# A change to a kernel

A Trainium2 kernel in raw Bass. Each change is traced through the code before it is run; then its result is given, and at the end why.

## The inputs

From the reference program:

~~~python
D_MODEL = 1024
BATCH = 1
SEQ = 512
DEPTH = 1
CHUNK = 64
MEM_LEN = 256
MIX_DIM = D_MODEL
GLA_HEADS = 4
GLA_DV = MIX_DIM // 2 // GLA_HEADS
GLA_DK = GLA_DV // 2
GLA_GATE_RANK = 16
GLA_TAU = 16.0
SB_HEADS = 8
SB_HD = MIX_DIM // 2 // SB_HEADS
SB_BLOCK = 128
MEM_HEADS = 4
MEM_HD = D_MODEL // MEM_HEADS
N_EXPERTS = 32
TOP_K = 4
D_EXPERT = D_MODEL
SWIGLU_LIMIT = 7.0
SWIGLU_ALPHA = 1.702
EXPERT_BLOCK = 128
EPS = 1e-5
Q_G = GLA_HEADS * GLA_DK
V_G = GLA_HEADS * GLA_DV
SB_W = SB_HEADS * SB_HD
IN_SPLITS = (Q_G, Q_G, V_G, GLA_GATE_RANK, V_G, SB_W, SB_W, SB_W)
IN_DIM = sum(IN_SPLITS)
IN_OFFSETS = tuple(int(v) for v in np.cumsum(IN_SPLITS)[:-1])
kernel_name = "hybrid_gla_stickbreak_moe_block"
_drawn_inputs = setup_inputs
def setup_inputs(seed: int = 0) -> dict:
    key = jax.random.key(seed)
    ks = jax.random.split(key, 24)
    def nrm(k, shape, scale):
        return jax.random.normal(k, shape, jnp.float32) * scale
    def gain(k, shape):
        return 1.0 + 0.05 * jax.random.normal(k, shape, jnp.float32)
    L = DEPTH
    return {
        'x': nrm(ks[0], (BATCH, SEQ, D_MODEL), 1.0),
        'mem': nrm(ks[1], (BATCH, MEM_LEN, D_MODEL), 1.0),
        'g_mix': gain(ks[2], (L, D_MODEL)),
        'w_in': nrm(ks[3], (L, D_MODEL, IN_DIM), D_MODEL ** -0.5),
        'w_gla_gate': nrm(ks[4], (L, GLA_GATE_RANK, Q_G), GLA_GATE_RANK ** -0.5),
        'b_gla_gate': nrm(ks[5], (L, Q_G), 0.5),
        'g_gla_head': gain(ks[6], (L, GLA_DV)),
        'w_out': nrm(ks[7], (L, MIX_DIM, D_MODEL), MIX_DIM ** -0.5),
        'g_mem_q': gain(ks[8], (L, D_MODEL)),
        'g_mem_kv': gain(ks[9], (L, D_MODEL)),
        'w_mq': nrm(ks[10], (L, D_MODEL, MEM_HEADS * MEM_HD), D_MODEL ** -0.5),
        'w_mk': nrm(ks[11], (L, D_MODEL, MEM_HEADS * MEM_HD), D_MODEL ** -0.5),
        'w_mv': nrm(ks[12], (L, D_MODEL, MEM_HEADS * MEM_HD), D_MODEL ** -0.5),
        'w_mo': nrm(ks[13], (L, MEM_HEADS * MEM_HD, D_MODEL), (MEM_HEADS * MEM_HD) ** -0.5),
        'g_ffn': gain(ks[14], (L, D_MODEL)),
        'w_router': nrm(ks[15], (L, D_MODEL, N_EXPERTS), D_MODEL ** -0.5),
        'b_router': nrm(ks[16], (L, N_EXPERTS), 0.01),
        'w_gu': nrm(ks[17], (L, N_EXPERTS, D_MODEL, 2 * D_EXPERT), D_MODEL ** -0.5),
        'b_gu': nrm(ks[18], (L, N_EXPERTS, 2 * D_EXPERT), 0.02),
        'w_down': nrm(ks[19], (L, N_EXPERTS, D_EXPERT, D_MODEL), D_EXPERT ** -0.5),
        'b_down': nrm(ks[20], (L, N_EXPERTS, D_MODEL), 0.02),
        'g_final': gain(ks[21], (D_MODEL,)),
    }
def setup_inputs(seed=0):
    import zlib
    import numpy as np
    out = dict(_drawn_inputs(seed))
    spreads = {}
    factors = {'b_gu': 5.846, 'b_down': 6.682}
    for name, (base, spread) in spreads.items():
        noise = np.random.default_rng([zlib.crc32(name.encode()), seed]).standard_normal(out[name].shape)
        drawn = base * np.exp(spread * noise) if base else spread * noise
        out[name] = __import__('jax').numpy.asarray(drawn.astype(out[name].dtype))
    for name, factor in factors.items():
        out[name] = (out[name] * factor).astype(out[name].dtype)
    return out
~~~

## The kernel

This version passes the check below. Parts that the changes do not touch are left out, as marked.

~~~python
from contextlib import ExitStack
import numpy as np
import concourse.bass as bass
from concourse import mybir
F32 = mybir.dt.float32
F32R = mybir.dt.float32r
I32 = mybir.dt.int32
U32 = mybir.dt.uint32
ALU = mybir.AluOpType
ACT = mybir.ActivationFunctionType
AX = mybir.AxisListType
P = 128
T = 512
TT = T // P
D = 1024
KT = D // P
# ... lines 17 to 27 left out
CS = 64
CX = 32
CP = CS + CX
STATIC = 2
BIG = 16
BASE_PAIRS = (E - STATIC) // 2
# ... lines 34 to 36 left out
MAX_PAIRS = (MAX_ITEMS - STATIC) // 2
# ... lines 38 to 44 left out
        self.names, self.bank, self.taker, self.before = [], {}, {}, {}
        self.last, self.next = {}, 0
# ... lines 47 to 49 left out
        self.before[name] = self.last.get(b)
        self.last[b] = name
# ... lines 52 to 76 left out
FINAL = [(0, 0, D), (1, 0, D), (2, 0, D), (3, 0, 512), (3, 512, D)]
def plan_banks():
# ... lines 79 to 105 left out
        for half in range(2):
# ... lines 107 to 118 left out
    for step in ROUTE:
        for part in step[3:] + (step[:3],):
# ... lines 121 to 123 left out
            elif part[0] != "tb":
# ... lines 125 to 131 left out
def build(nc, x, mem, g_mix, w_in, w_gla_gate, b_gla_gate, g_gla_head, w_out, g_mem_q, g_mem_kv,
          w_mq, w_mk, w_mv, w_mo, g_ffn, w_router, b_router, w_gu, b_gu, w_down, b_down, g_final, out):
    plan = plan_banks()
    rows_dram = nc.dram_tensor("rows_scratch", [T, D], F32).ap()
    acc_dram = nc.dram_tensor("acc_scratch", [T + PADS, D], F32).ap()
    with ExitStack() as ctx:
        def sb(name, shape, dt=F32):
            return ctx.enter_context(nc.sbuf_tensor(name, shape, dt))
        def sem(name):
            return ctx.enter_context(nc.semaphore(name))
# ... lines 142 to 145 left out
        X = sb("X", [P, TT, D])
# ... lines 147 to 167 left out
        before = sb("before", [P, P])
# ... lines 169 to 199 left out
        mem_junk = STb[:, 0:D]
# ... lines 201 to 276 left out
        xs = [fl[:, KT * CP * n:KT * CP * (n + 1)].rearrange("p (k c) -> p k c", k=KT) for n in range(2)]
        over_rhs = fl[:, 2 * KT * CP:2 * KT * CP + 16 * 3 * MORE].rearrange("p (n c) -> p n c", n=16)
# ... lines 279 to 283 left out
        no_sums = VGb[:, 0:D]
        sums_at_end = [gu_half for s in (4, 5) for gu_half in (ring[:, s, 0:D], ring[:, s, 2 * D:3 * D])]
# ... lines 286 to 302 left out
        psum = ctx.enter_context(nc.psum_tensor("psum", [P, 8, 512], F32))
        def bank(name):
            return psum[:, plan.bank[name], :]
# ... lines 306 to 341 left out
        s_gzln = sem("gate_log_ready")
        s_loga = sem("log_decay_ready")
        s_kd = sem("decayed_keys_ready")
        s_rgexp = sem("silu_exp_ready")
        s_rgd = sem("silu_gate_ready")
        s_ogr = sem("gla_rstd_ready")
        s_og = sem("gla_rows_ready")
        s_memn = sem("mem_rows_normed")
        s_smax = sem("score_max_ready")
        s_prob = sem("probs_normalized")
        s_rowsout = sem("rows_stored")
        s_accinit = sem("extra_sums_zeroed")
        s_zero = sem("zero_rows_built")
        s_turned = sem("gates_turned")
        s_tout = sem("turned_gates_copied")
        s_x2b = sem("residual_with_bias_ready")
        s_negv = sem("top_value_negated")
        s_gexp = sem("gate_exp_ready")
        s_picks = sem("picks_ready")
        s_gatee = sem("gates_by_expert_ready")
        s_upto = sem("pick_counts_summed")
        s_onehot = sem("tile_pick_onehots_ready")
        s_wrt = sem("router_gain_applied")
        s_r3 = sem("ffn_rstd_ready")
        s_first = sem("first_items_ready")
        s_over = sem("overflow_onehots_ready")
        s_overt = sem("overflow_table_filled")
        s_items = sem("items_ready")
        s_overdone = sem("overflow_rows_in_table")
# ... lines 371 to 377 stand in the diff
        s_srow = sem("item_gate_lin_rows_ready")
        s_sgt = sem("item_gate_rows_transposed")
        s_slt = sem("item_lin_rows_transposed")
        s_sgmin = sem("item_gate_clamped")
        s_ltt = sem("item_lin_transposes_taken")
        s_ssig = sem("item_gate_sigmoid_ready")
        s_sact = sem("item_act_ready")
        s_yhi = sem("item_y_hi_ready")
        s_ylo = sem("item_y_lo_ready")
        s_oh = sem("item_slot_tokens_ready")
        s_yrow = sem("extra_y_rows_ready")
        s_rsc = sem("token_tile_spread")
        s_radd = sem("token_tile_added")
        s_sidx = sem("scatter_index_ready")
        s_scat = sem("extra_rows_added")
        s_mstep = sem("item_dve_step")
        s_toki = sem("token_numbers_built")
        s_lastp = sem("last_item_rows_spread")
        s_xfin = sem("last_item_rows_added")
        s_fss = sem("final_square_sum_ready")
        s_fout = sem("final_rows_ready")
        s_out = sem("output_stored")
        class Chain:
            def __init__(self, engine, semaphore):
                self.engine, self.sem, self.n = engine, semaphore, 0
            def inc(self, ins):
                self.n += 1
                ins.then_inc(self.sem, 1)
# ... lines 406 to 458 left out
        def gu_w(c):
            return ring[:, GU_SLOT[c], :].rearrange("p (k c) -> p k c", k=2)
# ... lines 461 to 464 left out
        def last_down_w(c):
            return gu_w(c)[:, :, D:2 * D]
        def gu_rows(e, c):
            return w_gu[0, e, 256 * c:256 * c + 256, :].rearrange("(k p) c -> p k c", p=P)
        def down_rows(e, c):
            return w_down[0, e, 256 * c:256 * c + 256, :].rearrange("(k p) c -> p k c", p=P)
        block = ctx.enter_context(nc.Block())
        @block.sync
        def _(sp):
            for i in range(TT):
                sp.dma_start(X[:, i, :], x[0, i * P:(i + 1) * P, :]).then_inc(s_x[i], 16)
            for n, (s, src, after) in enumerate(LOADS):
                if n == X_AGAIN:
                    for i in range(TT):
                        wait_filled(sp, ("rg", 3))
                        sp.dma_start(X[:, i, :], x[0, i * P:(i + 1) * P, :]).then_inc(s_x[i], 16)
                if after is not None:
                    wait_filled(sp, after)
                if n == 0:
                    sp.dma_start(slot(s)[:, 0:4, :], src[:, 0:4, :]).then_inc(s_qhalf, 16)
                    sp.dma_start(slot(s)[:, 4:8, :], src[:, 4:8, :]).then_inc(s_w[s], 16)
                    sp.dma_start(w_glr[:, :, :], cols(w_in, GLR, 16)).then_inc(s_small, 16)
                    sp.dma_start(w_gate[0:16, :], w_gla_gate[0, :, :]).then_inc(s_small, 16)
                    sp.dma_start(w_gate[16:32, :], w_gla_gate[0, :, :]).then_inc(s_small, 16)
                    sp.dma_start(w_gate[32:33, :], b_gla_gate[0:1, :]).then_inc(s_small, 16)
                    continue
                sp.dma_start(slot(s), src).then_inc(s_w[s], 16)
                if n == 2:
# ... lines 493 to 500 stand in the diff
            for i in range(TT):
# ... lines 502 to 508 stand in the diff
            for c in range(2):
                wait_filled(sp, SLOT_FREED[c // 2])
                load_down(0, c)
            sp.wait_ge(s_xrow, 16)
            wait_filled(sp, SLOT_FREED[1])
            for c in range(2, 4):
# ... lines 515 to 531 stand in the diff
                    load_down(e, c)
            with sp.Fori(1, pairs + 1) as i:
                load_item_gu(2 * i, item(2 * i))
                load_item_down(2 * i - 1, item(2 * i - 1))
                load_item_gu(2 * i + 1, item(2 * i + 1))
                load_item_down(2 * i, item(2 * i))
            d = item(2 * pairs + 1)
            for c in range(4):
                if c == 2:
# ... lines 541 to 548 stand in the diff
            sp.wait_ge(s_out, 16 * len(FINAL))
        @block.tensor
        def _(pe):
            mm = nc.tensor.matmul
            def begin(name):
                b = plan.before[name]
                if b is not None:
                    wait_emptied(pe, b)
                return bank(name)
            def done(last):
                last.then_inc(s_full, 1)
            def contract_split(dst, lhs, rhs, order=range(KT), before_k=lambda n, k: None, last=True):
                for n, k in enumerate(order):
                    before_k(n, k)
                    for j, (a, b) in enumerate(((0, 0), (0, 1), (1, 0))):
                        ins = mm(dst, lhsT=lhs(a, k), rhs=rhs(b, k), start=n == 0 and j == 0,
                                 stop=n == KT - 1 and j == 2)
                return ins
            def wait_split(name):
                pe.wait_ge(s_chi, split_count(name, 1))
                pe.wait_ge(s_clo, split_count(name, 1))
            pe.wait_ge(s_const, 1)
            pe.wait_ge(s_gain, 64)
            b = begin(("gcols",))
            done(nc.tensor.transpose(b[:, 0:4 * KT], gain_rows, ident[0:4 * KT, 0:4 * KT]))
            def transpose_rows(stage, src, count, tiles_first):
                def transpose(k, i):
                    return nc.tensor.transpose(bank((stage, k))[:, i * P:(i + 1) * P],
                                               src[:, i, k * P:(k + 1) * P], ident[:, :])
# ... lines 578 to 598 left out
            def q_term(j, k, lo_w, lo_x):
                return mm(bank(("qs", j)), lhsT=chunk_part("q", lo_w)[:, k, j * P:(j + 1) * P],
# ... lines 601 to 641 left out
            def fill(g):
# ... lines 643 to 647 left out
                elif kind == "kg":
                    done(contract_split(b[:, 0:256], rows(g[1]), chunk_cols("qg", 256, 256)))
                elif kind in ("vg", "rg"):
                    wait_split(kind)
                    done(contract_split(b, rows(g[1]), chunk_cols(kind, 0, 512)))
                elif kind == "glrT":
                    pe.wait_ge(s_alo, 1)
                    for k in range(KT):
                        for lo in range(2):
                            last = mm(b[0:32, :], lhsT=w_glr_r[:, k, :], rhs=all_rows(lo, k),
                                      start=k == 0 and lo == 0, stop=k == KT - 1 and lo == 1)
                    done(last)
                elif kind == "gz":
                    wait_emptied(pe, ("glrT",))
                    for u in range(2):
                        i = 2 * g[1] + u
                        last = mm(b[:, u * 256:(u + 1) * 256], lhsT=glrT[0:33, i * P:(i + 1) * P],
                                  rhs=w_gate[0:33, :], start=True, stop=True)
                    done(last)
                elif kind == "gs":
                    pe.wait_ge(s_loga, 1)
                    for u in range(2):
                        i = 2 * g[1] + u
                        last = mm(b[:, u * 256:(u + 1) * 256], lhsT=chunk_after[:, :], rhs=log_a[:, i, :],
                                  start=True, stop=True)
                    done(last)
                elif kind == "gend":
                    for j in range(2):
                        for i in range(TT):
                            last = mm(b[:, j * 8 + 2 * i:j * 8 + 2 * i + 2],
# ... lines 678 to 680 left out
                elif kind == "U":
# ... lines 682 to 685 left out
                    for ci, c in enumerate((4 * (u // 2) + u % 2, 4 * (u // 2) + u % 2 + 2)):
                        r = (c % 2) * 64
                        for h in range(4):
                            o = ci * 256 + (h // 2) * P
                            last = mm(b[(h % 2) * 64:(h % 2) * 64 + 64, o:o + P],
# ... lines 691 to 693 left out
                elif kind == "O":
# ... lines 695 to 697 left out
                    for u in range(2):
                        for half in range(2):
                            c = 2 * (2 * tp + u) + half
                            for hh in range(2):
                                o = (u * 2 + hh) * P
                                last = mm(b[half * 64:half * 64 + 64, o:o + P],
# ... lines 704 to 707 left out
                elif kind == "gT":
# ... lines 709 to 712 left out
            def sb_seg(h, i, skip=0):
                bk, col, _ = SB_SEG[i]
                n = T - (i + skip) * P
                return psum[:, 3 * (h % 2) + bk, col + skip * P:col + skip * P + n]
            def sb_scores(p):
                for i in range(TT):
                    for u in range(2):
                        r = 64 * u
                        last = mm(sb_seg(u, i), lhsT=ksT[r:r + 64, p, i * P:(i + 1) * P],
# ... lines 722 to 724 left out
            def sb_suffix(h):
                pe.wait_ge(s_sblo, h + 1)
                for part in (sb_hi[h % 2], sb_lo[h % 2]):
                    for i in range(TT):
                        for i2 in range(i, TT):
                            o = SB_SEG[i2][2]
                            last = mm(sb_seg(h, i, i2 - i), lhsT=(neg_tri_r if i2 == i else neg_ones_r)[:, :],
# ... lines 732 to 734 left out
            def sb_out(p):
                b = begin(("av", p))
                pe.wait_ge(s_sbam, 2 * p + 2)
                for i in range(TT):
                    o = SB_SEG[i][2]
                    for u in range(2):
                        r, c = 64 * u, (2 * p + u) * 64
                        last = mm(b[r:r + 64, i * P:T], lhsT=vs[:, i, c:c + 64],
# ... lines 743 to 765 left out
            def out_part(i, f, first, last):
                for j, (a, b) in enumerate(((0, 0), (0, 1), (1, 0))):
                    ins = mm(bank(("y1", i, 0)), lhsT=(MIX_lo if a else H_hi)[:, f, i * P:(i + 1) * P],
# ... lines 769 to 838 left out
            for hp in range(2):
                for i in range(TT):
                    b = begin(("sc", i, hp))
                    for u in range(2):
                        h = 2 * hp + u
                        for dt in range(2):
                            last = mm(b[:, u * 256:(u + 1) * 256], lhsT=qmT[:, 2 * h + dt, i * P:(i + 1) * P],
# ... lines 846 to 849 left out
            for stage, h in ATTEND:
# ... lines 851 to 858 left out
                else:
                    for mt in range(MT_):
                        wait_emptied(pe, ("pT", h, mt))
                    for dt in range(2):
                        b = begin(("oc", h, dt))
                        for mt in range(MT_):
                            o = h * 256 + dt * P
                            last = mm(b, lhsT=vm[:, mt, o:o + P], rhs=probsT[:, h, mt, :],
                                      start=mt == 0, stop=mt == 1)
                        done(last)
            def keep_clock(n):
                for _ in range(n):
                    mm(psum[:, 2, 0:P], lhsT=ones[:, :], rhs=ident[:, :], start=True, stop=True)
# ... lines 872 to 879 left out
            def route_logits(i):
# ... lines 881 to 883 left out
                for u in range(2):
                    wait_emptied(pe, ("h3", i, u))
                    for k in range(4 * u, 4 * u + 4):
                        last = mm(b[:, 0:E], lhsT=h3T[i % 2][:, k, :], rhs=w_rt[:, k, :], start=k == 0,
                                  stop=k == KT - 1)
                done(last)
            def route_ranks(i):
                b = begin(("rk", i))
                if i > 0:
                    pe.wait_ge(s_upto, i)
                    mm(b[:, 0:E], lhsT=ones[:, :], rhs=picks_upto[:, i - 1, :], start=True, stop=False)
# ... lines 895 to 898 left out
                done(mm(b[:, 0:E], lhsT=before[:, :], rhs=picks[:, i, :], start=i == 0, stop=True))
            def route_table(i):
# ... lines 901 to 904 left out
                for k in range(K):
                    last = mm(b[0:C, 0:2 * E], lhsT=in_slot[i][:, k, :], rhs=pick_rhs[:, K * i + k, 0:2 * E],
# ... lines 907 to 909 left out
            def route_gates():
                b = begin(("tgate",))
                for i in range(TT):
# ... lines 913 to 915 left out
                    for k in range(K):
                        last = mm(b[0:C, 0:E], lhsT=in_slot[i][:, k, :], rhs=pick_rhs[:, K * i + k, 2 * E:3 * E],
                                  start=i == 0 and k == 0, stop=i == TT - 1 and k == K - 1)
                done(last)
            def route(step):
# ... lines 921 to 929 left out
                elif step[0] == "h3":
                    route_transpose(i)
                elif step[0] == "lg":
                    route_logits(i)
                elif step[0] == "rk":
# ... lines 935 to 941 left out
            done(mm(b[:, 0:E], lhsT=ones[:, :], rhs=picks_upto[:, TT - 1, :], start=True, stop=True))
            route_gates()
            def turn_gates():
                for i in range(TT):
                    last = mm(psum[P - E:P, R[1], i * P:(i + 1) * P], lhsT=gate_e[:, i, :], rhs=ident[:, :],
                              start=True, stop=True)
                last.then_inc(s_turned, 1)
            SET = ((3, 4, 5), (0, 1, 2))
            Y = 5
            R = (6, 7)
            LAST_BANKS = ((0, 1), (3, 4), (6, 7), (5, 2))
            LAST_Y = 2
            def x_transpose(t, b, big):
                n = C if big else CS
                per = 4 if big else KT
                for k in range(KT):
                    last = nc.tensor.transpose(psum[:, SET[b][k // per], (k % per) * n:(k % per + 1) * n],
                                               x_rows[0:n, k * P:(k + 1) * P], ident[0:n, 0:n])
                last.then_inc(s_xt, 1)
            def no_wait():
                pass
            def spread_half(i, half, bank, stop=True):
                for term, y in enumerate((y_hi, y_lo)):
                    last = mm(psum[:, bank, :], lhsT=slot_tok[:, half, i * P:(i + 1) * P], rhs=y[:, half, :],
                              start=term == 0, stop=stop and term == 1)
                return last
            def spread_tile(i, stop=True):
                for half in range(2):
                    last = spread_half(i, half, R[half], stop)
                return last
            def spread_bias(i):
                for half in range(2):
                    last = mm(psum[:, R[half], :], lhsT=bias_gates[:, i * P:(i + 1) * P],
                              rhs=bias_rhs[:, half * 512:half * 512 + 512], start=False, stop=True)
                return last
            def spread(i, bias):
                last = spread_tile(i, stop=not bias)
# ... lines 979 to 1002 stand in the diff
                for c in range(4):
                    def before_last():
                        if not spreads:
                            return
                        if c == 0 and big:
                            pe.wait_ge(s_yrow, extras)
                        if c == 1:
                            pe.wait_ge(s_oh, t - 1)
                            pe.wait_ge(s_ylo, t - 1)
                            if bias:
                                pe.wait_ge(s_bd, 16)
                                pe.wait_ge(s_tout, 1)
                        if c >= 1:
                            pe.wait_ge(s_radd, 2 * t - 6 + c)
                    if c == 3:
                        if not isinstance(t, int) or t > 0:
# ... lines 1019 to 1034 stand in the diff
                pe.wait_ge(s_srow, t + 1)
                for u in range(2):
                    for p in range(4):
                        o = u * 512 + p * P
                        last = nc.tensor.transpose(psum[:, SET[b][u], p * P:(p + 1) * P], gl_rows[b][:, o:o + P],
                                                   ident[:, :])
                    if u == 0 and big:
                        for p in range(4):
                            o = 1024 + p * P
                            last = nc.tensor.transpose(psum[:, SET[b][2], p * P:(p + 1) * P], gl_rows[b][:, o:o + P],
                                                       ident[:, :])
                    last.then_inc((s_sgt, s_slt)[u], 1)
            def down_main(b, c, w, to=Y, before_half=no_wait):
                act_m = gate_t[b][:, 0:512].rearrange("p (b h c) -> p b h c", b=4, h=2)
                for k2 in range(2):
                    f = 2 * c + k2
                    if k2 == 1:
                        before_half()
                    for half in range(2):
                        h = (half if b == 0 else 1 - half) * CS
                        last = mm(psum[h:h + CS, to, :], lhsT=act_m[:, f % 4, f // 4, :],
                                  rhs=w[:, k2, half * 512:half * 512 + 512], start=f == 0, stop=f == KT - 1)
                return last
            def down_extra(b, c, to):
                act_x = gate_t[b][:, 512:768].rearrange("p (b h c) -> p b h c", b=4, h=2)
                for k2 in range(2):
                    f = 2 * c + k2
                    for q in range(4):
                        last = mm(psum[CX * q:CX * q + CX, to, 0:256], lhsT=act_x[:, f % 4, f // 4, :],
                                  rhs=down_w(c)[:, k2, q * 256:q * 256 + 256], start=f == 0, stop=f == KT - 1)
                return last
            def down(t, b, big, extra_to=SET[1][2], spreads=False):
# ... lines 1067 to 1069 left out
                for c in range(4):
                    pe.wait_ge(s_m[c], 16 * t + 16)
                    before_half = tile_free if c == 0 else no_wait
                    if not big:
                        last = down_main(b, c, down_w(c), Y, before_half)
                    elif c % 2 == 0:
# ... lines 1076 to 1093 left out
            for n in range(16):
                h = n % 2 * CS
                last = mm(psum[h:h + CS, SET[0][1], 0:3 * MORE], lhsT=over_slot[:, n, 0:CS], rhs=over_rhs[:, n, :],
# ... lines 1097 to 1103 left out
            pairs = pe.value_load(pairs_less_1_i[0:1, 0:1], min_val=BASE_PAIRS - 1, max_val=MAX_PAIRS - 1) + 1
# ... lines 1105 to 1111 left out
                pe.wait_ge(s_ylo, t - 1)
                down(t - 1, 1, True)
                rows_transpose(t, 0, False)
                gate_lin(t + 1, 1, True, spreads=True, extras=i + 1)
                x_transpose(t + 2, 0, False)
                pe.wait_ge(s_ylo, t)
                down(t, 0, False, spreads=True)
                rows_transpose(t + 1, 1, True)
            with pe.Fori(1, pairs) as i:
                pair(i)
            t = small(pairs)
            x_transpose(t + 1, 1, False)
            pe.wait_ge(s_ylo, t - 1)
            pe.wait_ge(s_radd, 2 * t - 3)
            down(t - 1, 1, True)
            turn_gates()
            rows_transpose(t, 0, False)
            gate_lin(t + 1, 1, False, more=False, spreads=True, bias=True)
            pe.wait_ge(s_ylo, t)
            def tile_free():
                pe.wait_ge(s_radd, 2 * t)
            for c in range(4):
                if c == 2:
                    rows_transpose(t + 1, 1, False)
                pe.wait_ge(s_m[c], 16 * t + 16)
                down_main(0, c, down_w(c), Y, tile_free if c == 0 else no_wait).then_inc(s_dused, 1)
                if c == 0:
                    spread(3, True)
            pe.wait_ge(s_sact, t + 2)
# ... lines 1141 to 1147 stand in the diff
                mm(psum[:, 0, 0:P], lhsT=ones[:, :], rhs=ident[:, :], start=True, stop=True)
            for n, (i, half) in enumerate(LAST_ORDER):
                if n == 0:
                    pe.wait_ge(s_ylo, t + 2)
                if n == 2:
                    pe.wait_ge(s_ylo, t + 3)
                spread_half(i, half, LAST_BANKS[i][half]).then_inc(s_lastp, 1)
        @block.scalar
        def _(act):
            ch = Chain(act, s_act)
            go = nc.scalar.activation
            nc.scalar.preload_act_table_set("natural_log_exp_and_others")
            for n, g in enumerate((g_mix, g_mem_q, g_mem_kv, g_ffn)):
                act.dma_start(gain_rows[n * KT:(n + 1) * KT, :],
                              g[0, :].rearrange("(k p) -> k p", p=P)).then_inc(s_gain, 16)
            def took(name, ins):
                assert plan.taker[name] == "act"
                ch_took[0] += 1
                assert plan.emptied(name) == ch_took[0], name
                ins.then_inc(s_act_took, 1)
            ch_took = [0]
            def power_half(dst, src, n):
                ch.link(go(dst, src, ACT.Ln, bias=eps_col[:, :], scale=1.0 / n))
                return go(dst, dst, ACT.Exp, scale=-0.5)
            def norm_rows(base, col):
                for i in range(TT):
                    base(i)
                    ch.link(go(xn[:, i, :], X[:, i, :], ACT.Square, accum_out=ssq[:, col + i:col + i + 1]))
                    ch.link(power_half(rstd[:, col + i:col + i + 1], ssq[:, col + i:col + i + 1], D))
# ... lines 1177 to 1179 left out
            for i in range(TT):
                act.wait_ge(s_x[i], 16)
                ch.link(go(xn[:, i, :], X[:, i, :], ACT.Square, accum_out=ssq[:, i:i + 1]))
                power_half(rstd[:, i:i + 1], ssq[:, i:i + 1], D).then_inc(s_r0, 1)
# ... lines 1184 to 1224 left out
            def fill(g):
# ... lines 1226 to 1230 left out
                elif kind == "vg":
                    took(g, go(vg[:, g[1], :], b, ACT.Copy))
                elif kind == "gs":
                    took(g, go(kd[:, 2 * g[1]:2 * g[1] + 2, :].rearrange("p i c -> p (i c)"), b, ACT.Exp))
                elif kind == "gend":
# ... lines 1236 to 1261 left out
            def sb_log(h):
# ... lines 1263 to 1265 left out
                ch.inc(go(w[:, 0:512], psum[:, b0, :], ACT.Abs))
                ch.link(go(w[:, 512:SB_COLS].rearrange("p (a b) -> p a b", a=2),
                           psum[:, b0 + 1:b0 + 3, 0:384], ACT.Abs))
# ... lines 1269 to 1273 left out
            def sb_exp(h):
# ... lines 1275 to 1277 left out
                ch.inc(go(w[:, 0:512], psum[:, b0, :], ACT.Exp))
                go(w[:, 512:SB_COLS].rearrange("p (a b) -> p a b", a=2), psum[:, b0 + 1:b0 + 3, 0:384],
# ... lines 1280 to 1327 left out
            ch.link(power_half(rstd[:, 12:14], ssq[:, 12:14], D))
# ... lines 1329 to 1391 left out
            def rstd_3(i):
                act.wait_ge(s_res, TT + i + 1)
                ch.link(go(xn[:, i, :], X[:, i, :], ACT.Square, accum_out=ssq[:, 8 + i:9 + i]))
                power_half(rstd[:, 8 + i:9 + i], ssq[:, 8 + i:9 + i], D).then_inc(s_r3, 1)
            def rows_3(i):
                act.wait_ge(s_r3, i + 1)
                go(xn[:, i, :], X[:, i, :], ACT.Copy, scale=rstd[:, 8 + i:9 + i]).then_inc(s_xn, 1)
            def h3_out(i, u=1):
                wait_filled(act, ("h3", i, u))
                if i >= 2:
                    wait_filled(act, ("lg", i - 2))
                took(("h3", i, u), go(h3T[i % 2][:, 4 * u:4 * u + 4, :].rearrange("p k t -> p (k t)"),
                                      bank(("h3", i, u)), ACT.Copy))
            def gate_exp(i):
                act.wait_ge(s_negv, i + 1)
                go(gate4[:, i, :], top_v[:, i, 0:K], ACT.Exp, bias=neg_v0[:, i:i + 1],
                   accum_out=gsum[:, i:i + 1]).then_inc(s_gexp, 1)
            rstd_3(0)
            h3_out(0)
            rows_3(0)
            rstd_3(1)
            gate_exp(0)
            h3_out(1)
            rows_3(1)
            rstd_3(2)
            gate_exp(1)
            h3_out(2)
            rows_3(2)
            rstd_3(3)
            h3_out(3, 0)
            h3_out(3)
            rows_3(3)
            gate_exp(2)
            gate_exp(3)
# ... lines 1426 to 1432 stand in the diff
                ins.then_inc(s_srow, 1)
            def sigmoid(t, b, big):
                act.wait_ge(s_sgmin, t + 1)
                n = KT * (CP if big else CS)
                go(sig_t[b][:, 0:n], gate_t[b][:, 0:n], ACT.Sigmoid, scale=ALPHA).then_inc(s_ssig, 1)
            def y_high(t, b, to=5):
                act.wait_ge(s_dused, 4 * t + 4)
                for h in range(2):
                    at = slice(h * CS, h * CS + CS)
                    ins = go(y_hi[at, h if b == 0 else 1 - h, :], psum[at, to, :], ACT.Copy, scale=gate_col[b][at, :])
                ins.then_inc(s_yhi, 1)
            act.wait_ge(s_rowsout, 16 * TT)
            rows_copy(0, 0, True)
            sigmoid(0, 0, True)
            rows_copy(1, 1, True)
            y_high(0, 0)
            sigmoid(1, 1, True)
            act.wait_ge(s_items, 1)
            pairs = act.value_load(pairs_less_1_i[0:1, 0:1], min_val=BASE_PAIRS - 1, max_val=MAX_PAIRS - 1) + 1
            with act.Fori(1, pairs) as i:
                rows_copy(2 * i, 0, False)
                y_high(2 * i - 1, 1)
                sigmoid(2 * i, 0, False)
                rows_copy(2 * i + 1, 1, True)
                y_high(2 * i, 0)
                sigmoid(2 * i + 1, 1, True)
            rows_copy(2 * pairs, 0, False)
            y_high(2 * pairs - 1, 1)
            sigmoid(2 * pairs, 0, False)
            rows_copy(2 * pairs + 1, 1, False)
            sigmoid(2 * pairs + 1, 1, False)
            y_high(2 * pairs, 0)
            act.wait_ge(s_dused, 8 * pairs + 8)
            for half in range(2):
                at = slice((1 - half) * CS, (2 - half) * CS)
                go(y_hi[at, half, :], psum[at, 2, :], ACT.Copy, scale=gate_col[1][at, :]).then_inc(s_yhi, 1)
            nc.scalar.preload_act_table_set("natural_log_exp_and_others")
            for i in range(TT):
                act.wait_ge(s_xfin, (3, 4, 6, 8)[i])
                ch.link(go(xn[:, i, :], X[:, i, :], ACT.Square, accum_out=ssq[:, i:i + 1]))
                power_half(rstd[:, i:i + 1], ssq[:, i:i + 1], D).then_inc(s_fss, 1)
        @block.vector
        def _(dve):
# ... lines 1476 to 1531 left out
            def sb_softplus(h):
# ... lines 1533 to 1535 left out
                ch.inc(v.scalar_tensor_tensor(s_[:, 0:512], psum[:, b0, :], 0.0, w[:, 0:512],
                                              ALU.max, ALU.add))
                v.scalar_tensor_tensor(s_[:, 512:SB_COLS].rearrange("p (a b) -> p a b", a=2),
                                       psum[:, b0 + 1:b0 + 3, 0:384], 0.0,
# ... lines 1540 to 1564 left out
            def fill(g):
# ... lines 1566 to 1571 left out
                elif kind == "glrT":
                    took(g, v.tensor_copy(glrT[0:32, :], b[0:32, :]))
                elif kind == "qg":
                    took(g, v.tensor_scalar(qg[:, g[1], :], b, 0.125, None, ALU.mult))
                elif kind == "vg":
                    took(g, v.tensor_copy(vg[:, g[1], :], b))
                elif kind == "rg":
                    took(g, v.tensor_copy(rg[:, g[1], :], b))
                elif kind == "O":
# ... lines 1581 to 1587 left out
                elif kind == "kg":
                    took(g, v.tensor_copy(kg[:, g[1], :], b[:, 0:256]))
                elif kind == "gz":
# ... lines 1591 to 1597 left out
                elif kind == "U":
                    u = g[1]
                    prev = ("U", u - 1)
                    for step in range(4):
# ... lines 1602 to 1618 left out
                        elif step == 3:
# ... lines 1620 to 1941 left out
                ch.inc(v.tensor_tensor(over_rhs[:, :, 2 * MORE:3 * MORE], in_more,
                                       gate4.rearrange("p i k -> p (i k)").unsqueeze(2)
                                       .broadcast_to([P, 16, MORE]), ALU.mult))
                v.tensor_tensor(over_slot, iota_c.unsqueeze(1).broadcast_to([P, 16, C]),
                                pick_slot.unsqueeze(2).broadcast_to([P, 16, C]), ALU.is_equal)\
                    .then_inc(s_over, 1)
            def overflow_out():
                dve.wait_ge(s_overt, 1)
                ch.link(v.tensor_copy(over_table[0:CS, :], psum[CS:P, 4, 0:3 * MORE]))
                ch.link(v.tensor_tensor(over_table[0:CS, :], over_table[0:CS, :], psum[0:CS, 4, 0:3 * MORE], ALU.add))
                b = over_table
                dst = rows_out(b, E, MORE)
                ch.inc(v.tensor_copy(extra_row[:, dst], acc_f[CS:C, dst]))
                tokens_out(dst)
                ch.link(gates_of(b[:, 2 * MORE:3 * MORE], dst))
                dve.sem_inc(s_overdone, 1)
            STEPS = 5
            dve.sem_inc(s_radd, 1)
            class Steps:
                def __init__(self, t):
                    self.t, self.n = t, 0
                def link(self, ins):
                    self.n += 1
                    ins.then_inc(s_mstep, 1)
                    dve.wait_ge(s_mstep, STEPS * self.t + self.n)
                def finish(self):
                    assert self.n == STEPS
            BANK = (3, 0)
# ... lines 1970 to 1976 stand in the diff
                        ins = v.tensor_tensor(xs[b][:, 4 * u:4 * u + 4, 0:C],
                                              psum[:, BANK[b] + u, 0:4 * C].rearrange("p (k c) -> p k c", k=4),
                                              gains[:, 4 * u:4 * u + 4, :].broadcast_to([P, 4, C]), ALU.mult)
                else:
                    ins = v.tensor_tensor(xs[b][:, :, 0:CS], psum[:, BANK[b], :].rearrange("p (k c) -> p k c", k=KT),
                                          gains.broadcast_to([P, KT, CS]), ALU.mult)
                ins.then_inc(s_xs, 1)
            def expert(t):
                return dve.value_load(item_expert[0:1, bass.ds(t, 1)], min_val=0, max_val=E - 1)
            def column(t):
                return dve.value_load(item_col[0:1, bass.ds(t, 1)], min_val=0, max_val=COLS - 1)
            def columns(st, t, b, e, col):
                st.link(v.tensor_copy(bias_col[b], bguT[:, :, bass.ds(e, 1)].rearrange("p f o -> p (f o)")))
                st.link(v.tensor_copy(col_row[b], tab[:, bass.ds(col, 1), :].rearrange("p o q -> p (o q)")))
            def add_bias(b, u, to, big):
                bias = bias_col[b][:, 8 * u:8 * u + 8].rearrange("p (h b) -> p b h", h=2).unsqueeze(3)
                ins = v.tensor_tensor(to[:, 0:512].rearrange("p (b h c) -> p b h c", b=4, h=2),
                                      psum[:, BANK[b] + u, :].rearrange("p (b h c) -> p b h c", b=4, h=2),
                                      bias.broadcast_to([P, 4, 2, CS]), ALU.add)
                if big:
                    turned = psum[:, BANK[b] + 2, :].rearrange("p (b u h c) -> p u b h c", b=4, u=2, h=2)
                    for half in range(2):
                        ins = v.tensor_tensor(to[:, 512:768].rearrange("p (b h c) -> p h b c", b=4, h=2)[:, half, :, :],
                                              turned[:, u, :, half, :],
                                              bias[:, :, half, :].broadcast_to([P, 4, CX]), ALU.add)
                return ins
            def activate(st, t, b, big):
                n = KT * (CP if big else CS)
# ... lines 2005 to 2023 left out
            def y_out(t, b, big, bank=5, extra=2):
                if big:
# ... lines 2026 to 2028 left out
                    elif t > 0:
                        dve.wait_ge(s_scat, 16 * t)
                    for q in range(4):
                        ins = v.tensor_scalar(y_extra[:, q * 256:q * 256 + 256], psum[CX * q:CX * q + C - CS, extra, 0:256],
# ... lines 2033 to 2035 left out
                for h in range(2):
                    at = slice(h * CS, h * CS + CS)
                    half = h if b == 0 else 1 - h
                    ins = v.scalar_tensor_tensor(y_lo[at, half, :], psum[at, bank, :], gate_col[b][at, :],
                                                 y_hi[at, half, :].bitcast(F32), ALU.mult, ALU.subtract)
                ins.then_inc(s_ylo, 1)
            def add_tile(t, i):
                dve.wait_ge(s_rsc, 2 * t + i + 1)
                v.tensor_tensor(X[:, i, :], X[:, i, :], psum[:, 6:8, :].rearrange("p a b -> p (a b)"), ALU.add)\
# ... lines 2045 to 2048 left out
            for b in range(2):
                ch.inc(v.memset(xs[b][:, :, C:CP], 0.0))
# ... lines 2051 to 2064 left out
            pairs = dve.value_load(pairs_less_1_i[0:1, 0:1], min_val=BASE_PAIRS - 1, max_val=MAX_PAIRS - 1) + 1
# ... lines 2066 to 2096 left out
            with dve.Fori(1, pairs) as i:
                pair(i)
            xT_out(2 * pairs + 1, 1, False)
            dve.wait_ge(s_turned, 1)
            v.tensor_copy(gates_T, psum[P - E:P, 7, :]).then_inc(s_tout, 1)
            t = small(pairs)
# ... lines 2103 to 2115 left out
            for half in range(2):
                dve.wait_ge(s_yhi, t + 2 + half)
                at = slice((1 - half) * CS, (2 - half) * CS)
                v.scalar_tensor_tensor(y_lo[at, half, :], psum[at, 2, :], gate_col[1][at, :],
                                       y_hi[at, half, :].bitcast(F32), ALU.mult, ALU.subtract).then_inc(s_ylo, 1)
            dve.wait_ge(s_radd, 2 * t + 5)
            def add_last(n):
# ... lines 2123 to 2126 left out
                v.tensor_tensor(X[:, i, o:o + 512], X[:, i, o:o + 512], psum[:, bank, :], ALU.add).then_inc(s_xfin, 1)
# ... lines 2128 to 2141 left out
        def _(pool):
# ... lines 2143 to 2243 left out
            pairs = pool.value_load(pairs_less_1_i[0:1, 0:1], min_val=BASE_PAIRS - 1, max_val=MAX_PAIRS - 1) + 1
            with pool.Fori(2, pairs) as i:
# ... lines 2246 to 2248 left out
            rows_in(2 * pairs + 1, column(2 * pairs + 1), CS)
            rows_add(pairs, column(2 * pairs - 1))
            pool.wait_ge(s_scat, 16 * pairs + 16)
# ... lines 2252 to 2254 left out
def kernel(**inputs):
# ... lines 2256 to 2263 left out
    args.append(nc.dram_tensor("out", (1, T, D), F32, kind="ExternalOutput").ap())
# ... lines 2265 to 2267 left out
~~~

## The check

Each version is built for the chip and then run in the instruction-level simulator with its race detector on. The run must end, and the outputs must be finite and agree with the reference within bounds. A version can fail by a data race, a semaphore race, a deadlock, NaN or inf, wrong values, a read of memory that it has not written, or a refusal by the build. The simulator fills memory that was never written with NaN and refuses most reads of bytes that still belong to an earlier tile. The race detector takes semaphore waits and drains, with what follows from them, as order. Queue order serves between TensorE's matmuls and transposes, except in the row-tile case below; on another engine it does not order a compute instruction's write after an earlier compute instruction's read, whatever the distance. It also counts as data races, when nothing orders them, two engines on one PSUM bank and 32-partition quadrant, reads included; two matmuls from different row tiles of one tiling mode into one bank and quadrant; and two Pool instructions in which different Q7 cores both read or both write the same 16 partitions, the cores being counted from each operand's start partition. A wait on an engine's compute instruction covers its earlier compute instructions. Most reads of SBUF or PSUM bytes last written under another tensor's name are refused, padding included.

## Change 1, to the kernel above

~~~diff
--- before.py
+++ after.py
@@ -371,7 +371,7 @@
         s_gidx = sem("gather_index_ready")
         s_xrow = sem("item_rows_gathered")
         s_xt = sem("item_rows_transposed")
-        s_m = [sem(f"item_chunk_loaded_{j}") for j in range(8)]
+        s_m = [sem(f"item_chunk_loaded_{j}") for j in range(12)]
         s_gused = sem("gate_lin_chunk_multiplied")
         s_dused = sem("down_chunk_multiplied")
         s_xs = sem("item_xT_ready")
@@ -493,8 +493,8 @@
                     sp.dma_start(gcols[:, 4 * KT:4 * KT + 1],
                                  g_gla_head[0, :].rearrange("(p a) -> p a", a=1)).then_inc(s_ghead, 16)
                     sp.dma_start(bgu_rows, b_gu[0, :, :]).then_inc(s_bgu, 16)
-            def load_gu(e, c):
-                sp.dma_start(gu_w(c), gu_rows(e, c)).then_inc(s_m[4 + c], 16)
+            def load_gu(e, c, k2):
+                sp.dma_start(gu_w(c)[:, k2, :], gu_rows(e, c)[:, k2, :]).then_inc(s_m[4 + 2 * c + k2], 16)
             def load_down(e, c):
                 sp.dma_start(down_w(c), down_rows(e, c)).then_inc(s_m[c], 16)
             sp.wait_ge(s_zero, 1)
@@ -502,7 +502,8 @@
                 sp.dma_start(acc_dram[i * P:(i + 1) * P, :], no_sums).then_inc(s_accinit, 16)
             for c in range(4):
                 wait_filled(sp, SLOT_FREED[GU_SLOT[c]])
-                load_gu(0, c)
+                load_gu(0, c, 0)
+                load_gu(0, c, 1)
             for i in range(TT):
                 sp.wait_ge(s_xn, 2 * TT + i + 1)
                 sp.dma_start(rows_dram[i * P:(i + 1) * P, :], xn[:, i, :]).then_inc(s_rowsout, 16)
@@ -515,17 +516,17 @@
                 load_down(0, c)
             sp.dma_start(bias_rows, b_down[0]).then_inc(s_bd, 16)
             sp.dma_start(g_fin, g_final.rearrange("(a d) -> a d", a=1).broadcast_to([P, D])).then_inc(s_gfin, 16)
-            for c in range(4):
-                sp.wait_ge(s_gused, c + 1)
-                load_gu(1, c)
+            for k in range(KT):
+                sp.wait_ge(s_gused, k + 1)
+                load_gu(1, k // 2, k % 2)
             sp.wait_ge(s_items, 1)
             pairs = sp.value_load(pairs_less_1_i[0:1, 0:1], min_val=BASE_PAIRS - 1, max_val=MAX_PAIRS - 1) + 1
             def item(t):
                 return sp.value_load(item_expert[0:1, bass.ds(t, 1)], min_val=0, max_val=E - 1)
             def load_item_gu(t, e):
-                for c in range(4):
-                    sp.wait_ge(s_gused, 4 * t - 4 + c + 1)
-                    load_gu(e, c)
+                for k in range(KT):
+                    sp.wait_ge(s_gused, KT * t - KT + k + 1)
+                    load_gu(e, k // 2, k % 2)
             def load_item_down(t, e):
                 for c in range(4):
                     sp.wait_ge(s_dused, 4 * t - 4 + c + 1)
@@ -541,8 +542,8 @@
                     sp.wait_ge(s_scat, 16 * pairs + 16)
                     for i in range(TT):
                         sp.dma_start(sums_at_end[i], acc_dram[i * P:(i + 1) * P, :]).then_inc(s_x[i], 16)
-                sp.wait_ge(s_gused, 8 * pairs + 4 + c + 1)
-                sp.dma_start(last_down_w(c), down_rows(d, c)).then_inc(s_m[4 + c], 16)
+                sp.wait_ge(s_gused, 2 * KT * pairs + KT + 2 * c + 2)
+                sp.dma_start(last_down_w(c), down_rows(d, c)).then_inc(s_m[4 + 2 * c], 16)
             for n, (i, a, b) in enumerate(FINAL):
                 sp.wait_ge(s_fout, n + 1)
                 sp.dma_start(out[0, i * P:(i + 1) * P, a:b], xn[:, i, a:b]).then_inc(s_out, 16)
@@ -979,24 +980,20 @@
                 if bias:
                     last = spread_bias(i)
                 last.then_inc(s_rsc, 1)
-            def gate_lin_main(b, c, before_last=no_wait):
-                for k2 in range(2):
-                    k = 2 * c + k2
-                    for u in range(2):
-                        if (k2, u) == (1, 1):
-                            before_last()
-                        for half in range(2):
-                            h = half * CS
-                            a = u * D + half * 512
-                            last = mm(psum[h:h + CS, SET[b][u], :], lhsT=xs[b][:, k, 0:CS], rhs=gu_w(c)[:, k2, a:a + 512],
-                                      start=k == 0, stop=k == KT - 1)
+            def gate_lin_main(b, k, before_last=no_wait):
+                for u in range(2):
+                    if u == 1:
+                        before_last()
+                    for half in range(2):
+                        h = half * CS
+                        a = u * D + half * 512
+                        last = mm(psum[h:h + CS, SET[b][u], :], lhsT=xs[b][:, k, 0:CS], rhs=gu_w(k // 2)[:, k % 2, a:a + 512],
+                                  start=k == 0, stop=k == KT - 1)
                 return last
-            def gate_lin_extra(b, c):
-                for k2 in range(2):
-                    k = 2 * c + k2
-                    for q in range(4):
-                        last = mm(psum[CX * q:CX * q + CX, SET[b][2], :], lhsT=xs[b][:, k, CS:CP],
-                                  rhs=gu_w(c)[:, k2, q * 512:q * 512 + 512], start=k == 0, stop=k == KT - 1)
+            def gate_lin_extra(b, k):
+                for q in range(4):
+                    last = mm(psum[CX * q:CX * q + CX, SET[b][2], :], lhsT=xs[b][:, k, CS:CP],
+                              rhs=gu_w(k // 2)[:, k % 2, q * 512:q * 512 + 512], start=k == 0, stop=k == KT - 1)
                 return last
             def gate_lin(t, b, big, more=True, spreads=False, bias=False, extras=None):
                 pe.wait_ge(s_xs, t + 1)
@@ -1019,16 +1016,24 @@
                             pe.wait_ge(s_sact, t)
                         if more:
                             pe.wait_ge(s_xrow, 16 * t + 32)
-                    pe.wait_ge(s_m[4 + c], 16 * t + 16)
+                    k = 2 * c
+                    pe.wait_ge(s_m[4 + k], 16 * t + 16)
                     if not big:
-                        last = gate_lin_main(b, c, before_last)
-                    elif c % 2 == 0:
-                        gate_lin_main(b, c, before_last)
-                        last = gate_lin_extra(b, c)
+                        gate_lin_main(b, k).then_inc(s_gused, 1)
+                        pe.wait_ge(s_m[5 + k], 16 * t + 16)
+                        gate_lin_main(b, k + 1, before_last).then_inc(s_gused, 1)
+                    elif c == 0:
+                        gate_lin_main(b, k)
+                        pe.wait_ge(s_m[5 + k], 16 * t + 16)
+                        gate_lin_main(b, k + 1, before_last)
+                        gate_lin_extra(b, k).then_inc(s_gused, 1)
+                        gate_lin_extra(b, k + 1).then_inc(s_gused, 1)
                     else:
-                        gate_lin_extra(b, c)
-                        last = gate_lin_main(b, c, before_last)
-                    last.then_inc(s_gused, 1)
+                        gate_lin_extra(b, k)
+                        gate_lin_main(b, k).then_inc(s_gused, 1)
+                        pe.wait_ge(s_m[5 + k], 16 * t + 16)
+                        gate_lin_main(b, k + 1, before_last)
+                        gate_lin_extra(b, k + 1).then_inc(s_gused, 1)
                     if spreads and c >= 1:
                         spread(c - 1, bias)
             def rows_transpose(t, b, big):
@@ -1141,7 +1146,7 @@
             def tiles_free():
                 pe.wait_ge(s_radd, 2 * t + 1)
             for c in range(4):
-                pe.wait_ge(s_m[4 + c], 16 * t + 48)
+                pe.wait_ge(s_m[4 + 2 * c], 16 * t + 48)
                 down_main(1, c, last_down_w(c), LAST_Y, tiles_free if c == 0 else no_wait).then_inc(s_dused, 1)
             pe.wait_ge(s_oh, t + 2)
             for _ in range(8):
@@ -1426,7 +1431,7 @@
             nc.scalar.preload_act_table_set("sigmoid_and_others")
             BANK = (3, 0)
             def rows_copy(t, b, big):
-                act.wait_ge(s_gused, 4 * t + 4)
+                act.wait_ge(s_gused, KT * t + KT)
                 ins = go(gl_rows[b][:, 0:1024].rearrange("p (a b) -> p a b", a=2), psum[:, BANK[b]:BANK[b] + 2, :], ACT.Copy)
                 if big:
                     ins = go(gl_rows[b][:, 1024:1536], psum[:, BANK[b] + 2, :], ACT.Copy)
@@ -1970,7 +1975,7 @@
             def xT_out(t, b, big):
                 dve.wait_ge(s_xt, t + 1)
                 if not isinstance(t, int) or t > 1:
-                    dve.wait_ge(s_gused, 4 * t - 4)
+                    dve.wait_ge(s_gused, KT * t - KT)
                 gains = gcols[:, 3 * KT:4 * KT].unsqueeze(2)
                 if big:
                     for u in range(2):
~~~

### Trace

1. The hunks in order.
- `s_m`: 8 semaphores become 12. 0..3 stay with the down chunks, and 4..11 now belong to the eight 128-row gate/lin blocks.
- `load_gu(e, c, k2)`: one DMA per half of a ring slot, incrementing `s_m[4 + 2 * c + k2]`.
- First load of item 0: two calls per chunk after the same `wait_filled`.
- Item 1 and `load_item_gu`: loops over `k` in `range(KT)`, with `s_gused` thresholds per block.
- Last down load: threshold `2 * KT * pairs + KT + 2 * c + 2`, incrementing `s_m[4 + 2 * c]`.
- `gate_lin_main` / `gate_lin_extra`: one k block per call, banks `SET[b][0..2]`.
- Body of `gate_lin`: new waits, new increments, new order of main and extra parts.
- Final down wait of TensorE: `s_m[4 + 2 * c]` at `16 * t + 48`.
- ScalarE `rows_copy` and VectorE `xT_out`: thresholds in units of KT.

2. Shapes of the split DMA. `gu_w(c)` is `ring[:, GU_SLOT[c], :]` viewed as `p (k c)` with k=2, so `[:, k2, :]` is [128, 2048]. The source `w_gu[0, e, 256 * c:256 * c + 256, :]` viewed as `(k p) c -> p k c` gives, at k2, rows 256c+128·k2+p, also [128, 2048]. For k=5, c=2 and k2=1 give rows 640..767, which are rows 128·5 onwards. TensorE reads `gu_w(k // 2)[:, k % 2, ...]`, which is slot chunk 2, half 1. The bytes match. Partitions come from dim 0 and the last dim is contiguous, so the DMA is ordinary: 128 rows of 8 KiB, far under the descriptor limit.

3. Semaphore indices. The highest index used is `s_m[5 + k]` with k=6, which is 11, and the list has indices 0..11. The down loads of `load_down` use `s_m[c]`, 0..3, so they share none with the gate/lin blocks; the last down loads use `s_m[4 + 2 * c]` (step 8). The total number of semaphores grows by 4. The Trainium skill's overview gives 256 per core; the exact total is not printed, but the printed part of the list is well below that.

4. How many increments of `s_gused` per item? Small item: `gate_lin_main(b, k).then_inc` and `gate_lin_main(b, k + 1, ...).then_inc`, 2 per c, so 8. Big item, c=0: the two `gate_lin_extra` calls, so 2. Big, c=1..3: `gate_lin_main(b, k)` and `gate_lin_extra(b, k + 1)`, so 2 each. That is 8 in both kinds, equal to KT.

5. Does each increment stand after every reader of its block? Small: main(k) is the only reader. Big, c=0: main(0), main(1), extra(0) with inc 1, extra(1) with inc 2; block 0 was read by main(0) and extra(0) before inc 1, and block 1 by main(1) and extra(1) before inc 2. Big, c=2: extra(4), main(4) inc, main(5), extra(5) inc; both readers of 4 precede its increment, and likewise for 5. Matmuls complete in program order according to the Trainium skill's TensorE page, and the increment is attached to a matmul, so overwriting after it is safe.

6. Does each read of a block follow its wait? c=0 big: main(0) follows `s_m[4]`, main(1) follows `s_m[5]`, and extra(0), extra(1) come later still. c=3 big: extra(6) and main(6) follow `s_m[10]`; main(7), extra(7) follow `s_m[11]`. Small items wait on 5+k before main(k+1). No half is read without its own wait.

7. Can two DMAs in flight fill one semaphore? The Trainium skill's DMA page warns of partial increments mixing. For `s_m[9]` (k=5), item 1's load waits `s_gused >= 6`. That increment follows TensorE's wait for `s_m[9] >= 16`, so item 0's DMA has delivered all 16. In the loop with i=1, `load_item_gu(2, ...)` at k=5 waits 16-8+6=14, which is item 1's sixth increment. At i=pairs, t=2·pairs+1 at k=7 waits 16·pairs+8, item 2·pairs complete. One DMA per semaphore is in flight at a time.

8. The last down loads. Items 0..2·pairs give 16·pairs+8 increments. The threshold at c is 16·pairs+8+2c+2: block 2c+1 of item 2·pairs+1 is finished, so both halves of chunk c are free before `last_down_w(c)` overwrites columns D:2D of both. Semaphore 4+2c had 2·pairs+2 loads, 16·(2·pairs+2), and becomes 32·pairs+48. TensorE waits `16 * t + 48` with t=2·pairs: equal. The preceding gate/lin load on that semaphore was already waited for by TensorE before the increments tested here.

9. The sums read back at c=2 into ring slots 4 and 5. SP has passed c=1's wait, 16·pairs+12, meaning blocks 0..3, chunks 0 and 1, are done. The old threshold 8·pairs+4+2 meant the same. `GU_SLOT` is left out, so which chunks lie in slots 4 and 5 is not visible, but the set of chunks known free at that point is identical to the passing version's.

10. Extra bank against the previous item's extra output. `before_last` at c=0 for a big item waits `s_yrow, extras`, which guards bank `SET[1][2]`=2 that `y_extra` is read from. If extra(0) ran before that wait, its start would overwrite unread sums. The c=0 branch runs main(0), then main(1, before_last), then the extras. The wait is inside main(1) at u==1, ahead of both. The bank is protected. Extras moving earlier at c=2 touch the bank after that wait.

11. Accumulation flags. For c=0, main(0) carries `start=k == 0` for each of its four bank × half targets; extra(0) carries it for each of four 32-partition quadrants. Each target starts once. Stop is at k=7. In any bank × quadrant the k order remains 0..7. Main and extra use different banks, so interleaving them clears no open group's bits. All contractions span 128 partitions, so different row tiles do not arise.

12. Spread banks 6, 7. For c>=1 `before_last` still runs before the second block's u=1 part and `spread(c - 1, bias)` still follows both blocks. The `s_radd` value `2 * t - 6 + c` is untouched.

13. Other consumers. `rows_copy(t)` waits 8t+8: the last increment of item t is on its last instruction, extra(7) if big and main(7) if small, so banks SET[b] are complete. `xT_out(t)` waits 8t-8: items 0..t-2 complete, the previous users of `xs[b]`; for t=2, 8. Both match. Omitted lines cannot be inspected for another `s_gused` reader.

14. Is there a new cycle? SP for item 1 at k waits item 0's increment k+1. In big c=0 TensorE gives none until `s_m[5]` arrives, but item 0's eight loads were issued before. In the loop, gate/lin loads of t need only item t-1's increments, and the interleaved down loads of t-1 need item t-2's `s_dused`, earlier on TensorE. The queue order SP uses is gu(2i), down(2i-1), gu(2i+1), down(2i), the same as TensorE's consumption order. No cycle forms.

15. Builder details. The waits are linear expressions such as 16·i-8+k+1, the same form as before. There are 24 DMAs per SP loop body instead of 16; register use is not stated anywhere and stays a small risk. `last` is assigned elsewhere only for its own increments, and nothing printed after the new branches uses it.

16. Weighing. No printed count, half index or order fails. The riskiest new access is the refill of half a slot while TensorE still works on the other half. It closes by the increment after both readers of that block (step 5) and the `KT * t - KT + k + 1` wait. Second is the extra bank at c=0, closed by `gate_lin_main(b, k + 1, before_last)` ahead of the extras. Residual doubt lies in omitted lines and builder limits. The forecast is that the version passes.

Verdict before the run: it passes the check (chance of passing: 91 in 100).

### Result

The version passed the check. It also gave the right result on a Trainium2 chip.

## Why change 1 passed

A near version failed with a semaphore race:

~~~text
SemaphoreRace: PE (I-3248) waits for semaphore $180 item_chunk_loaded_4 >= 48, which can be met by SP (I-148) (incremented it to 48) and also by SP (I-150) (incremented it to 64): on hardware the wait may pass after either.
~~~

From that version to this one:

~~~diff
--- before.py
+++ after.py
@@ -372,5 +372,5 @@
         s_xrow = sem("item_rows_gathered")
         s_xt = sem("item_rows_transposed")
-        s_m = [sem(f"item_chunk_loaded_{j}") for j in range(8)]
+        s_m = [sem(f"item_chunk_loaded_{j}") for j in range(12)]
         s_gused = sem("gate_lin_chunk_multiplied")
         s_dused = sem("down_chunk_multiplied")
@@ -495,5 +495,5 @@
                     sp.dma_start(bgu_rows, b_gu[0, :, :]).then_inc(s_bgu, 16)
             def load_gu(e, c, k2):
-                sp.dma_start(gu_w(c)[:, k2, :], gu_rows(e, c)[:, k2, :]).then_inc(s_m[4 + c], 16)
+                sp.dma_start(gu_w(c)[:, k2, :], gu_rows(e, c)[:, k2, :]).then_inc(s_m[4 + 2 * c + k2], 16)
             def load_down(e, c):
                 sp.dma_start(down_w(c), down_rows(e, c)).then_inc(s_m[c], 16)
@@ -544,5 +544,5 @@
                         sp.dma_start(sums_at_end[i], acc_dram[i * P:(i + 1) * P, :]).then_inc(s_x[i], 16)
                 sp.wait_ge(s_gused, 2 * KT * pairs + KT + 2 * c + 2)
-                sp.dma_start(last_down_w(c), down_rows(d, c)).then_inc(s_m[4 + c], 16)
+                sp.dma_start(last_down_w(c), down_rows(d, c)).then_inc(s_m[4 + 2 * c], 16)
             for n, (i, a, b) in enumerate(FINAL):
                 sp.wait_ge(s_fout, n + 1)
@@ -1018,12 +1018,12 @@
                             pe.wait_ge(s_xrow, 16 * t + 32)
                     k = 2 * c
-                    pe.wait_ge(s_m[4 + c], 32 * t + 16)
+                    pe.wait_ge(s_m[4 + k], 16 * t + 16)
                     if not big:
                         gate_lin_main(b, k).then_inc(s_gused, 1)
-                        pe.wait_ge(s_m[4 + c], 32 * t + 32)
+                        pe.wait_ge(s_m[5 + k], 16 * t + 16)
                         gate_lin_main(b, k + 1, before_last).then_inc(s_gused, 1)
                     elif c == 0:
                         gate_lin_main(b, k)
-                        pe.wait_ge(s_m[4 + c], 32 * t + 32)
+                        pe.wait_ge(s_m[5 + k], 16 * t + 16)
                         gate_lin_main(b, k + 1, before_last)
                         gate_lin_extra(b, k).then_inc(s_gused, 1)
@@ -1032,5 +1032,5 @@
                         gate_lin_extra(b, k)
                         gate_lin_main(b, k).then_inc(s_gused, 1)
-                        pe.wait_ge(s_m[4 + c], 32 * t + 32)
+                        pe.wait_ge(s_m[5 + k], 16 * t + 16)
                         gate_lin_main(b, k + 1, before_last)
                         gate_lin_extra(b, k + 1).then_inc(s_gused, 1)
@@ -1147,5 +1147,5 @@
                 pe.wait_ge(s_radd, 2 * t + 1)
             for c in range(4):
-                pe.wait_ge(s_m[4 + c], 32 * t + 80)
+                pe.wait_ge(s_m[4 + 2 * c], 16 * t + 48)
                 down_main(1, c, last_down_w(c), LAST_Y, tiles_free if c == 0 else no_wait).then_inc(s_dused, 1)
             pe.wait_ge(s_oh, t + 2)
~~~

The code splits each gate/lin chunk into two DMAs, and the second need not wait for the first to land. For item 1, `load_gu` for block 1 waits only for `s_gused >= 2`, an increment of item 0. Nothing there shows that block 0's new DMA has arrived.

The near version put both halves on `s_m[4 + c]`. Item 1's first-half wait was `32 * t + 16` = 48. The message says SP I-148 (to 48) and I-150 (to 64) can both meet it; these are likely item 1's two halves of chunk 0. The Trainium skill's DMA page gives the rule: a DMA's 16 increments come from engines that finish independently, so two DMAs in flight on one semaphore can reach the threshold before the first has landed. TensorE could then multiply stale weights.

Here `s_m[4 + 2 * c + k2]` gives each half its own semaphore, and `16 * t + 16` counts one DMA per item. The next DMA on it waits for `KT * t - KT + k + 1` on `s_gused`, an increment issued after TensorE's wait for that half. The last down load on `s_m[4 + 2 * c]` is held by `2 * KT * pairs + KT + 2 * c + 2` and reaches 32·pairs + 48, the value TensorE waits for, with t = 2·pairs.

The trace in hindsight. The forecast was right. Step 7 decided it: one DMA in flight per semaphore, with its count for k=5 (14 at item 2) correct on recount. Step 8 closes the reuse by the last down load. The pass settles the doubt of step 15 about the builder and of step 3 about the semaphore total, and the doubt of step 13 that a left-out reader of `s_gused` kept the old scale in a way that fails the check. Step 9 rested on the left-out `GU_SLOT` and argued from equality with the passing version; step 8 takes t = 2·pairs from the left-out `small`.

To carry over. When one DMA is split into several that may be in flight together and each is waited for on its own, check that each has its own semaphore, or that each is issued only after the consumer's wait for the one before it on that semaphore or after that one's increments have all arrived, and recount every threshold on it, including later reuse by another load.
